# A change to a kernel

A Trainium2 kernel in Tile for eight cores. Each change is traced through the code before it is run; then its result is given, and at the end why.

## The inputs

From the reference program:

~~~python
D_MODEL = 1024
BATCH = 1
SEQ = 256
DEPTH = 2
HEAD_DIM = 64
HY_WIDTH = D_MODEL // 2
HY_ORDER = 2
HY_FILT_HIDDEN = 64
HY_POS_BANDS = 16
HY_EMB = 1 + 2 * HY_POS_BANDS
HY_FAST_DECAY_PCT = 0.3
HY_SLOW_DECAY_PCT = 1.5
HY_DECAY_TARGET = 1e-2
WINDOWS = (128, 512, 2048)
DILATIONS = (1, 4, 16)
N_GROUPS = 3
HEADS_PER_GROUP = 4
N_ATT_HEADS = N_GROUPS * HEADS_PER_GROUP
ATT_WIDTH = N_ATT_HEADS * HEAD_DIM
ATT_OUT = HEADS_PER_GROUP * HEAD_DIM
REL_BUCKETS = 32
REL_MAX_DISTANCE = 1024
D_FF = (8 * D_MODEL // 3) // 128 * 128
N_BRANCH = 2
IN_WIDTH = 3 * HY_WIDTH + 3 * ATT_WIDTH
EPS = 1e-6
NEG = -1e30
kernel_name = "hybrid_hyena_dilated_attn_macaron"
_first_inputs = setup_float32
_narrow_inputs = setup_float32
~~~

The reference program's inputs, by name, type and shape, before any split over the cores:

~~~text
x: bfloat16 [1, 256, 1024]
rel_bias: bfloat16 [32, 12]
ffn1_norm: bfloat16 [2, 1024]
ffn1_w_gate: bfloat16 [2, 1024, 2688]
ffn1_w_up: bfloat16 [2, 1024, 2688]
ffn1_w_down: bfloat16 [2, 2688, 1024]
mix_norm: bfloat16 [2, 1024]
w_in: bfloat16 [2, 1024, 3840]
w_gate: bfloat16 [2, 1024, 2048]
b_gate: bfloat16 [2, 2048]
hy_conv_w: bfloat16 [2, 3, 1536]
hy_conv_b: bfloat16 [2, 1536]
hy_filt_w1: bfloat16 [2, 33, 64]
hy_filt_b1: bfloat16 [2, 64]
hy_filt_w2: bfloat16 [2, 64, 64]
hy_filt_b2: bfloat16 [2, 64]
hy_filt_w3: bfloat16 [2, 64, 2048]
hy_skip: bfloat16 [2, 2, 512]
q_norm: bfloat16 [2, 64]
k_norm: bfloat16 [2, 64]
w_hy_proj: bfloat16 [2, 512, 1024]
w_at_proj: bfloat16 [2, 256, 1024]
w_out: bfloat16 [2, 1024, 1024]
ffn2_norm: bfloat16 [2, 1024]
ffn2_w_gate: bfloat16 [2, 1024, 2688]
ffn2_w_up: bfloat16 [2, 1024, 2688]
ffn2_w_down: bfloat16 [2, 2688, 1024]
~~~

## The kernel

This version passes the check below.

~~~python
import math
import numpy as np
import concourse.bass as bass
from concourse import mybir
A3 = ("core_a", "core_b", "hbm")
BF = mybir.dt.bfloat16
F16 = mybir.dt.float16
F32 = mybir.dt.float32
AF = mybir.ActivationFunctionType
OP = mybir.AluOpType
AX = mybir.AxisListType
EPS = 1e-6
NEG = -1e30
LAG = 3
FILL = (4, 6, 3)
ASC = 2.0 ** -6
GSC = 2.0 ** -5
def input_shard_spec():
    return {
        "ffn1_w_gate": (None, None, A3), "ffn1_w_up": (None, None, A3), "ffn1_w_down": (None, A3, None),
        "ffn2_w_gate": (None, None, A3), "ffn2_w_up": (None, None, A3), "ffn2_w_down": (None, A3, None),
        "w_hy_proj": (None, None, A3), "w_at_proj": (None, None, A3), "w_out": (None, None, A3),
    }
def _perm():
    return np.concatenate([np.arange(0, 256, 2), np.arange(1, 256, 2)])
def _bucket(rel):
    rel = np.asarray(rel)
    n = np.abs(rel)
    nf = np.maximum(n, 1).astype(np.float32)
    large = 8 + (np.log(nf / np.float32(8)) / np.float32(math.log(128.0)) * np.float32(8)).astype(np.int32)
    large = np.minimum(large, 15)
    return np.where(rel > 0, 16, 0) + np.where(n < 8, n, large)
def _constants():
    tok = _perm()
    t = np.linspace(0.0, 1.0, 256, dtype=np.float32)
    w = np.float32(2.0 * math.pi / 256) * np.arange(256, dtype=np.float32)
    f = np.linspace(1e-4, 15, 16, dtype=np.float32)
    z = np.concatenate([t[:, None], np.cos(f[None] * w[:, None]), -np.sin(f[None] * w[:, None])], axis=1)
    zT = np.ascontiguousarray(z[tok].T.astype(np.float32))
    deltas = np.abs(np.linspace(math.log(1e-2) / 1.5, math.log(1e-2) / 0.3, 512, dtype=np.float32))
    dec = np.exp(-t[:, None].astype(np.float64) * deltas[None])
    dec2 = np.stack([dec, dec], 1)
    dec2[0, 1] = 0.0
    dec2 = dec2[tok].reshape(2, 128, 2, 512).transpose(1, 0, 2, 3)
    th = np.pi * (2 * np.arange(256)[None, :] + 1) * tok[:, None] / 512.0
    c, s = np.cos(th), -np.sin(th)
    fw = np.stack([c[:, :128], c[:, 128:], s[:, :128], s[:, 128:]], 1)
    fwd = fw.reshape(2, 128, 4, 128).transpose(1, 0, 2, 3)
    inv = fw.transpose(2, 1, 0)
    oh = np.zeros((33, 5, 256), np.float32)
    for ci, (g, sh) in enumerate([(0, -1), (0, 0), (0, 1), (1, 0), (2, 0)]):
        for u in range(255):
            d = 2 * (u - 127) + sh
            ok = abs(d) <= 64 if g == 0 else (d % (4 if g == 1 else 16) == 0)
            if ok:
                oh[int(_bucket(d)), ci, u] = 1.0
            else:
                oh[32, ci, u] = 1.0
        oh[32, ci, 255] = 1.0
    eye = np.eye(128, dtype=np.float32)
    up = np.zeros((128, 128), np.float32)
    dn = np.zeros((128, 128), np.float32)
    for i in range(127):
        up[i, i + 1] = 1.0
        dn[i + 1, i] = 1.0
    msk = np.zeros((64, 6, 8), np.float32)
    for i, j in enumerate((2, 4, 1, 3, 5)):
        for c in range(8):
            msk[j * 8 + c, i, c] = 1.0
    return dict(msk=msk.astype(np.float16), zT=zT, dec=np.ascontiguousarray(dec2.astype(np.float16)),
                fwd=np.ascontiguousarray(fwd.astype(np.float16)), inv=np.ascontiguousarray(inv.astype(np.float16)),
                oh=np.ascontiguousarray(oh.reshape(33, 1280)).astype(np.float16),
                eye=np.ascontiguousarray(np.stack([eye, up, dn], 1)).astype(np.float16))
def kernel(tc, ins, outs):
    nc = tc.nc
    out = outs[0]
    pid = nc.partition_id()
    par = pid % 2
    omp = (pid + 1) % 2
    hd = pid // 2
    cst = {k: nc.inline_tensor(v, name="cst_" + k) for k, v in _constants().items()}
    V, S, G, T, SY = nc.vector, nc.scalar, nc.gpsimd, nc.tensor, nc.sync
    with tc.sbuf_pool(name="pers", bufs=1) as P, tc.sbuf_pool(name="work", bufs=2) as W, \
            tc.psum_pool(name="ps", bufs=8) as PSP, tc.tile_pool(name="dr", bufs=1, space=bass.MemoryType.DRAM) as DR:
        su_cm = tc.sbuf_pool(name="setup", bufs=1)
        SU = su_cm.__enter__()
        def ps(shape, dt=F32):
            return PSP.tile(shape, dt, name="ps", tag="ps")
        loads = []
        deferring = [False]
        def load(out, in_, lag=LAG):
            if deferring[0]:
                queue.append(lambda: load_now(out, in_, lag))
            else:
                load_now(out, in_, lag)
        def load_now(out, in_, lag):
            ins_ = pin(SY.dma_start(out=out, in_=in_))
            if lag == 6:
                return
            if len(loads) >= lag:
                tc.add_manual_dep(ins_.ins, loads[-lag].name,
                                  mybir.DependencyInfo(mybir.DependencyClass.Sync, mybir.DependencyReason.DATA), reason="pace")
            loads.append(ins_.ins)
        queue = []
        def flush(n, after=None):
            first = True
            for _ in range(min(n, len(queue))):
                queue.pop(0)()
                if first and after is not None:
                    tc.add_manual_dep(loads[-1], after.ins.name,
                                      mybir.DependencyInfo(mybir.DependencyClass.Sync, mybir.DependencyReason.DATA), reason="pace")
                first = False
        def pin(i):
            return tc.keep_in_program_order(i)
        S.preload_act_table_set("silu_and_others")
        nhalf = P.tile([128, 1], F32, name="nhalf")
        pin(V.memset(nhalf[:], -0.5))
        ones = P.tile([128, 512], BF, name="ones")
        V.memset(ones[:], 1.0)
        pw = ps([128, 512])
        for n in range(8):
            T.matmul(pw[:], ones[:, 0:128], ones[:], start=True, stop=True)
        def RSQ(o, i):
            G.tensor_tensor(o, i, nhalf[:].to_broadcast(list(i.shape)), OP.pow)
        xt = SU.tile([128, 2, 1024], BF, name="xt")
        xo = SU.tile([128, 2, 128], BF, name="xo")
        xsrc = ins["x"][0].rearrange("(i b) f -> i b f", b=2)
        for b in range(2):
            SY.dma_start(out=xt[:, b], in_=xsrc[:, b])
        eyes = P.tile([128, 3, 128], F16, name="eyes")
        SY.dma_start(out=eyes[:], in_=cst["eye"][:])
        eye, sup, sdn = eyes[:, 0, :], eyes[:, 1, :], eyes[:, 2, :]
        FW = {}
        for l in range(2):
            for n in ("ffn1", "ffn2"):
                if (n, l) == ("ffn2", 1):
                    FW[n, l] = FW["ffn1", 0]
                    continue
                FW[n, l] = (P.tile([128, 8, 2, 336], BF, name=f"{n}gu{l}"), P.tile([128, 2, 1024], BF, name=f"{n}da{l}"),
                            P.tile([80, 1024], BF, name=f"{n}db{l}"))
        rowsa = SU.tile([16, 128], BF, name="rowsa")
        SY.dma_start(out=rowsa[:], in_=ins["ffn1_norm"].rearrange("l (k p) -> (l k) p", p=128))
        zT = SU.tile([33, 256], F32, name="zT")
        load(zT[:], cst["zT"][:])
        w1b = SU.tile([33, 2, 64], BF, name="w1b")
        load(w1b[:], ins["hy_filt_w1"].rearrange("l k h -> k l h"), 6)
        w2b = SU.tile([128, 64], BF, name="w2b")
        load(w2b[:], ins["hy_filt_w2"].rearrange("l k h -> (l k) h"), 6)
        load(FW["ffn1", 0][0][:, :, 0, :], ins["ffn1_w_gate"][0].rearrange("(k p) f -> p k f", p=128))
        fb = SU.tile([128, 2], BF, name="fb")
        load(fb[:, 0:1], ins["hy_filt_b1"].rearrange("l (h o) -> (l h) o", o=1), 6)
        load(fb[:, 1:2], ins["hy_filt_b2"].rearrange("l (h o) -> (l h) o", o=1), 6)
        oh = SU.tile([33, 1280], F16, name="oh")
        load(oh[:], cst["oh"][:], 6)
        tab = SU.tile([33, 3], BF, name="tab")
        V.memset(tab[32:33, :], NEG)
        load(tab[0:32, :], ins["rel_bias"].rearrange("r (g h) -> r g h", h=4)[:, :, bass.ds(hd, 1)], 6)
        w3b = SU.tile([128, 4, 64], BF, name="w3b")
        load(w3b[:], ins["hy_filt_w3"].rearrange("l k (q c) -> (l k) q c", q=4)[:, :, bass.ds(pid * 64, 64)], 6)
        dec = SU.tile([128, 4, 64], F16, name="dec")
        load(dec[:], cst["dec"].rearrange("p b d c -> p (b d) c")[:, :, bass.ds(pid * 64, 64)], 6)
        load(FW["ffn1", 0][0][:, :, 1, :], ins["ffn1_w_up"][0].rearrange("(k p) f -> p k f", p=128))
        rows = SU.tile([64, 128], BF, name="rows")
        V.memset(rows[:], 0.0)
        rowix = {}
        r = 0
        for n in ("ffn1_norm", "mix_norm", "ffn2_norm"):
            SY.dma_start(out=rows[r:r + 16, :], in_=ins[n].rearrange("l (k p) -> (l k) p", p=128))
            for l in range(2):
                rowix[n, l] = r + 8 * l
            r += 16
        def load_gu(n, l, split):
            gu = FW[n, l][0]
            for j, w in enumerate(("gate", "up")):
                src = ins[f"{n}_w_{w}"][l].rearrange("(k p) f -> p k f", p=128)
                st = 8 // split
                for q in range(split):
                    load(gu[:, q * st:(q + 1) * st, j, :], src[:, q * st:(q + 1) * st])
        def load_d(n, l, split):
            gu, da, db = FW[n, l]
            d = ins[f"{n}_w_down"][l]
            if split == 1:
                load(da[:], d[0:256, :].rearrange("(j p) f -> p j f", p=128))
            else:
                for j in range(2):
                    load(da[:, j], d[j * 128:(j + 1) * 128, :])
            load(db[:], d[256:336, :])
        wi = [P.tile([128, 8, 768], BF, name=f"wi{l}") for l in range(2)]
        wgt = [P.tile([128, 8, 256], BF, name=f"wgt{l}") for l in range(2)]
        why = [P.tile([64, 8, 128], BF, name=f"why{l}") for l in range(2)]
        wat = [P.tile([64, 4, 128], BF, name=f"wat{l}") for l in range(2)]
        wo = [P.tile([128, 8, 128], BF, name=f"wo{l}") for l in range(2)]
        def load_wi(l, idx):
            src = ins["w_in"][l].rearrange("(k p) f -> p k f", p=128)
            cols = []
            for t in (0, 1, 2):
                cols.append((t * 512, pid * 64))
            for (t, g) in ((1, 0), (2, 0), (0, 0), (0, 1), (0, 2), (1, 1), (1, 2), (2, 1), (2, 2)):
                cols.append((1536 + t * 768 + g * 256, hd * 64))
            for i in idx:
                base, dyn = cols[i]
                load(wi[l][:, :, i * 64:(i + 1) * 64], src[:, :, base:base + 512 if i < 3 else base + 256][:, :, bass.ds(dyn, 64)])
        def load_wg(l, ts=(0, 1)):
            gsrc = ins["w_gate"][l].rearrange("(k p) f -> p k f", p=128)
            for t in ts:
                for q in range(2):
                    load(wgt[l][:, q * 4:q * 4 + 4, t * 128:(t + 1) * 128],
                         gsrc[:, q * 4:q * 4 + 4, t * 1024:(t + 1) * 1024][:, :, bass.ds(pid * 128, 128)])
        def load_wp(l):
            load(wat[l][:], ins["w_at_proj"][l].rearrange("(c p) f -> p c f", p=64))
            load(why[l][:], ins["w_hy_proj"][l].rearrange("(c p) f -> p c f", p=64))
            src = ins["w_out"][l].rearrange("(k p) f -> p k f", p=128)
            for q in range(2):
                load(wo[l][:, q * 4:q * 4 + 4], src[:, q * 4:q * 4 + 4])
        rowix["bg", 0] = r
        SY.dma_start(out=rows[r:r + 4, :], in_=ins["b_gate"].rearrange("l (t f) -> (l t) f", t=2)[:, bass.ds(pid * 128, 128)])
        r += 4
        for n in ("q_norm", "k_norm"):
            rowix[n] = r
            SY.dma_start(out=rows[r:r + 2, 0:64], in_=ins[n][:, :])
            r += 2
        SY.dma_start(out=xo[:], in_=xsrc[:, :, bass.ds(pid * 128, 128)])
        msk = SU.tile([64, 6], F16, name="msk")
        SY.dma_start(out=msk[:], in_=cst["msk"][:, :, bass.ds(pid, 1)].rearrange("p j o -> p (j o)"))
        load_d("ffn1", 0, 1)
        crow = SU.tile([1, 22, 64], BF, name="crow")
        cbrow = P.tile([1, 6, 64], BF, name="cbrow")
        load(crow[:, 0:18, :], ins["hy_conv_w"].rearrange("l a (t c) -> (l a t) c", t=3).unsqueeze(0)[:, :, bass.ds(pid * 64, 64)], 6)
        load(crow[:, 18:22, :], ins["hy_skip"].rearrange("l o c -> (l o) c").unsqueeze(0)[:, :, bass.ds(pid * 64, 64)], 6)
        load(cbrow[:], ins["hy_conv_b"].rearrange("l (t c) -> (l t) c", t=3).unsqueeze(0)[:, :, bass.ds(pid * 64, 64)], 6)
        fwd = P.tile([128, 2, 4, 128], F16, name="fwd")
        load(fwd[:], cst["fwd"][:])
        load_wi(0, (3, 4, 0, 1, 2, 5, 6, 7, 8, 9, 10, 11))
        inv = P.tile([128, 4, 256], F16, name="inv")
        onesd = P.tile([128, 1], BF, name="onesd")
        V.memset(onesd[:], 1.0 / 1024)
        eyeb = P.tile([128, 128], BF, name="eyeb")
        V.tensor_copy(eyeb[:], eye)
        RS = 0.5 / ASC
        NS = 42
        xg = {i: P.tile([128, 2, 8, 128], F16, name=f"xg{i}") for i in range(1, 4)}
        xg[4], xg[5] = xg[1], xg[2]
        ssg = {i: P.tile([128, 2, 8], F32, name=f"ssg{i}") for i in range(1, 6)}
        a2 = {}
        for i in range(4):
            a2[i] = P.tile([128, 2, 8, 128], F16, name=f"a2{i}") if i < 2 else a2[i - 2]
        hyr = P.tile([64, 8, 256], F16, name="hyr")
        atr = P.tile([64, 8, 128], F16, name="atr")
        yg = P.tile([128, 2, 8, 128], F16, name="yg")
        og = xg[3][:].bitcast(BF)
        shared = [t[:] for t in [xg[1], xg[2], xg[3]] + list(ssg.values()) + [a2[0], a2[1], hyr, atr, yg]]
        cc_cm = tc.collective(replica_groups=[list(range(8))], shared_outs=shared, sems=NS)
        cc = cc_cm.__enter__()
        nsem = [0]
        def bcast(dst, src, acq, **kw):
            s = cc.sems[nsem[0]]
            nsem[0] += 1
            inc = cc.remote_dma_broadcast_einops(dst, src, remote_sem=s, **kw)
            cc.wait_inc(s, inc, acquire=[acq])
        gt = P.tile([128, 2, 4, 256], F16, name="gt")
        hT = SU.tile([128, 2, 8, 128], F16, name="hT")
        h0s = []
        for b in range(2):
            ss = SU.tile([128, 1], F32, name="ss0", bufs=2)
            S.activation(gt[:, b].bitcast(BF).rearrange("p r f -> p (r f)"), xt[:, b, :], AF.Square, accum_out=ss[:])
            V.tensor_scalar(ss[:], ss[:], 1.0 / 1024, EPS, OP.mult, OP.add)
            RSQ(ss[:], ss[:])
            h0 = SU.tile([128, 1024], F16, name="h0", bufs=2)
            V.tensor_scalar_mul(h0[:], xt[:, b, :], ss[:])
            h0s.append(h0)
        pca = ps([128, 16], BF)
        T.transpose(pca[:], rowsa[:], eyeb[0:16, 0:16])
        g0 = SU.tile([128, 16], F32, name="g0")
        V.tensor_copy(g0[:], pca[:])
        for b in range(2):
            pt = ps([128, 8, 128], F16)
            for k in range(8):
                T.transpose(pt[:, k, :], h0s[b][:, k * 128:(k + 1) * 128], eye)
            V.tensor_tensor(hT[:, b, 0:6], pt[:, 0:6], g0[:, 0:6].unsqueeze(2).to_broadcast([128, 6, 128]), OP.mult)
            for k in (6, 7):
                S.activation(hT[:, b, k], pt[:, k], AF.Copy, scale=g0[:, k:k + 1])
        pw = ps([128, 512])
        for n in range(4):
            pin(T.matmul(pw[:], ones[:, 0:128], ones[:], start=True, stop=True))
        bgh = P.tile([128, 4], F32, name="bgh")
        gqk = P.tile([128, 2, 2], F32, name="gqk")
        gcur = P.tile([128, 5, 3], F32, name="gcur")
        xres = P.tile([128, 256], F32, name="xres")
        xrg = P.tile([128, 256], F32, name="xrg")
        def setup_cols():
            i0 = rowix["bg", 0]
            V.tensor_scalar_mul(bgh[:], colv[:, i0:i0 + 4], 0.5)
            for t, n in enumerate(("q_norm", "k_norm")):
                V.tensor_scalar_mul(gqk[:, :, t], colv[:, rowix[n]:rowix[n] + 2], 0.125 if t == 0 else 1.0)
            pown = ps([128, 6])
            sel = SU.tile([64, 128], BF, name="sel")
            V.tensor_copy(sel[:], rows[:])
            T.matmul(pown[:], sel[:], msk[:], start=True, stop=True)
            for q, sc in enumerate((GSC, GSC * RS, GSC * 0.5)):
                V.tensor_scalar_mul(gcur[:, :, q], pown[:, 0:5], sc)
            for b in range(2):
                pt = ps([128, 128], BF)
                T.transpose(pt[:], xo[:, b, :], eyeb[:])
                V.tensor_copy(xres[:, b * 128:(b + 1) * 128], pt[:])
            V.tensor_scalar_mul(xrg[:], xres[:], gcur[:, 0, 0:1])
        def send_x(i, b, pr, scale, q, wm=0):
            bs = slice(b * 128, (b + 1) * 128)
            x16 = W.tile([128, 128], F16, name="x16")
            ev = V.scalar_tensor_tensor(x16[:], pr[:], gcur[:, i - 1, q:q + 1], xrg[:, bs], OP.mult, OP.add)
            bcast(xg[i][:, b], x16[:], xg[i][:, b], repeat="R p f -> S p R f")
            flush({(2, 1): 8, (3, 0): 2, (3, 1): 4, (4, 0): 2, (4, 1): 99}.get((i, b), 0), ev)
            V.scalar_tensor_tensor(xres[:, bs], pr[:], scale, xres[:, bs], OP.mult, OP.add)
            sq = W.tile([128, 128], BF, name="sq")
            S.activation(sq[:], xres[:, bs], AF.Square)
            pm = ps([128, 1])
            T.matmul(pm[:], sq[:], onesd[:], start=True, stop=True)
            if wm:
                warm(sq[:], wm)
            sc = W.tile([128, 1], F32, name="sc")
            V.tensor_copy(sc[:], pm[:])
            bcast(ssg[i][:, b], sc[:], ssg[i][:, b], repeat="R p f -> S p (R f)")
            if i < 5:
                S.activation(xrg[:, bs], xres[:, bs], AF.Copy, scale=gcur[:, i, 0:1])
        def reduce_x(fi, b, i, wm=0):
            pr = ps([128, 128])
            for R in range(8):
                T.matmul(pr[:], eye, a2[fi][:, b, R, :], start=(R == 0), stop=(R == 7))
            send_x(i, b, pr, RS, 1, wm)
        def bcast_row(col, dst, mul):
            dgn = W.tile([128, 128], F16, name="dgn")
            V.tensor_scalar(dgn[:], eye, col, mul, OP.mult, OP.mult)
            pb = ps([128, 128])
            T.matmul(pb[:], ones[:, 0:128], dgn[:], start=True, stop=True)
            V.tensor_copy(dst, pb[:])
        def norm_col(i, b):
            ms = W.tile([128, 1], F32, name="ms")
            V.reduce_sum(ms[:], ssg[i][:, b], AX.X)
            V.tensor_scalar(ms[:], ms[:], EPS, None, OP.add)
            RSQ(ms[:], ms[:])
            return ms
        BL = ((0, 128), (128, 128), (256, 80))
        class FF:
            def __init__(self, n, l, b, fi, rhs, norm=None):
                self.w = FW[n, l]
                self.b, self.fi, self.rhs, self.norm = b, fi, rhs, norm
                self.pg = {}
                self.rb = None
                self.act = W.tile([128, 3, 128], F16, name="act")
            def gu(self, j, qs=(0, 1)):
                o, m = BL[j]
                if j not in self.pg:
                    self.pg[j] = ps([128, 2, 128])
                pg = self.pg[j]
                for q in qs:
                    for k in range(8):
                        T.matmul(pg[0:m, q, :], self.w[0][:, k, q, o:o + m], self.rhs[:, k, :], start=(k == 0), stop=(k == 7))
            def col(self):
                self.ms = norm_col(*self.norm)
            def bc(self):
                self.rb = W.tile([128, 128], F32, name="rb")
                bcast_row(self.ms[:], self.rb[:], 1.0 / GSC)
            def acts(self, j):
                o, m = BL[j]
                pg, rb, act = self.pg[j], self.rb, self.act
                s = W.tile([128, 128], F16, name="s")
                if rb is None:
                    S.activation(s[0:m], pg[0:m, 0, :], AF.Silu)
                    V.scalar_tensor_tensor(act[0:m, j, :], pg[0:m, 1, :], ASC, s[0:m], OP.mult, OP.mult)
                else:
                    gr = W.tile([128, 128], F16, name="gr")
                    ur = W.tile([128, 128], F16, name="ur")
                    V.tensor_tensor(gr[0:m], pg[0:m, 0, :], rb[0:m], OP.mult)
                    S.activation(s[0:m], gr[0:m], AF.Silu)
                    V.scalar_tensor_tensor(ur[0:m], pg[0:m, 1, :], ASC, rb[0:m], OP.mult, OP.mult)
                    V.tensor_tensor(act[0:m, j, :], s[0:m], ur[0:m], OP.mult)
            def down(self, act_only=False):
                _, da, db = self.w
                act = self.act
                part = W.tile([128, 8, 128], F16, name="part")
                for hf in range(2):
                    pd = ps([128, 4, 128])
                    for o in range(4):
                        c = (hf * 4 + o) * 128
                        for j in range(2):
                            T.matmul(pd[:, o, :], da[:, j, c:c + 128], act[:, j, :], start=(j == 0), stop=False)
                        T.matmul(pd[:, o, :], db[:, c:c + 128], act[0:80, 2, :], start=False, stop=True)
                    if hf == 0 or act_only:
                        S.activation(part[:, hf * 4:hf * 4 + 4, :], pd[:], AF.Copy)
                    else:
                        ev = V.tensor_copy(part[:, 4:8, :], pd[:])
                bcast(a2[self.fi][:, self.b], part[:], a2[self.fi][:, self.b], rearrange="R p S f -> S p R f")
                if self.fi in (1, 2):
                    flush(3 if self.fi == 2 else 2, ev)
        def table(name):
            tc.keep_in_program_order(S.preload_act_table_set(name))
        def warm(stat, n):
            pw = ps([128, 512])
            for _ in range(n):
                T.matmul(pw[0:stat.shape[1], :], stat, ones[0:stat.shape[0], :], start=True, stop=True)
        cvw = [P.tile([128, 3, 192], F16, name=f"cw{l}") for l in range(2)]
        bt = P.tile([128, 512], BF, name="bt")
        def filters():
            w1f = SU.tile([33, 2, 64], F32, name="w1f")
            V.tensor_copy(w1f[:], w1b[:])
            w2f = SU.tile([128, 64], F32, name="w2f")
            V.tensor_copy(w2f[:], w2b[:])
            fbf = SU.tile([128, 2], F32, name="fbf")
            V.tensor_copy(fbf[:], fb[:])
            MAG = 12582912.0
            def sin_of(pm, bias, dst):
                a = SU.tile([128, 256], F32, name="sa")
                nn = SU.tile([128, 256], F32, name="sn")
                V.tensor_scalar(a[:], pm[:], bias, None, OP.add)
                V.tensor_scalar(nn[:], a[:], 1.0 / (2 * math.pi), MAG, OP.mult, OP.add)
                V.tensor_scalar(nn[:], nn[:], MAG, -2 * math.pi, OP.subtract, OP.mult)
                V.tensor_tensor(a[:], a[:], nn[:], OP.add)
                V.tensor_scalar(a[:], a[:], 3.14159, -3.14159, OP.min, OP.max)
                S.activation(dst, a[:], AF.Sin)
            pm = ps([128, 256])
            for l in range(2):
                T.matmul(pm[l * 64:(l + 1) * 64, :], w1f[:, l, :], zT[:], start=True, stop=True)
            h1 = SU.tile([128, 256], F32, name="h1")
            sin_of(pm, fbf[:, 0:1], h1[:])
            yield
            pm2 = ps([128, 256])
            for l in range(2):
                q = slice(l * 64, (l + 1) * 64)
                T.matmul(pm2[q, :], w2f[q, :], h1[q, :], start=True, stop=True)
            h2 = SU.tile([128, 256], F16, name="h2")
            sin_of(pm2, fbf[:, 1:2], h2[:])
            yield
            kd = SU.tile([128, 2, 2, 2, 2, 64], F16, name="kd")
            for l in range(2):
                q = slice(l * 64, (l + 1) * 64)
                for tb in range(2):
                    pk = ps([128, 4, 64])
                    T.matmul(pk[:].rearrange("p a c -> p (a c)"), h2[q, tb * 128:(tb + 1) * 128], w3b[q].rearrange("p a c -> p (a c)"), start=True, stop=True)
                    for o in range(2):
                        V.tensor_tensor(kd[:, tb, :, l, o, :], pk[:, o * 2:o * 2 + 2, :], dec[:, tb * 2:tb * 2 + 2], OP.mult)
            sqk = SU.tile([128, 2, 2, 2, 2, 64], BF, name="sqk")
            S.activation(sqk[:], kd[:], AF.Square)
            yield
            pss = ps([128, 2])
            for hf in range(2):
                n = 0
                for tb in range(2):
                    for d in range(2):
                        (pin if n == 0 else (lambda x: x))(T.matmul(pss[:, hf:hf + 1], sqk[:, tb, d, hf].rearrange("p o c -> p (o c)"), ones[:, 0:1], start=(n == 0), stop=(n == 3)))
                        n += 1
            rsc = SU.tile([128, 2], F32, name="rsc")
            V.tensor_scalar(rsc[:], pss[:], EPS, None, OP.add)
            RSQ(rsc[:], rsc[:])
            yield
            pmn = SU.tile([128, 2, 2, 256], F16, name="pmn")
            kf = kd[:].rearrange("p t d l o c -> p t d (l o c)")
            V.tensor_tensor(pmn[:, 0], kf[:, :, 0, :], kf[:, :, 1, :], OP.add)
            V.tensor_tensor(pmn[:, 1], kf[:, :, 0, :], kf[:, :, 1, :], OP.subtract)
            rs = SU.tile([128, 256], F32, name="rs")
            for hf in range(2):
                bcast_row(rsc[:, hf:hf + 1], rs[:, hf * 128:(hf + 1) * 128], 1.0 / 256)
            skb = SU.tile([128, 256], F32, name="skb")
            for n0, n1 in ((0, 512), (512, 1024), (1024, 1408)):
                pb = ps([128, 512])
                T.matmul(pb[:, 0:n1 - n0], ones[0:1, 0:128], crow[:].rearrange("p a c -> p (a c)")[:, n0:n1], start=True, stop=True)
                for l in range(2):
                    a, e = max(n0, l * 576), min(n1, l * 576 + 576)
                    if a < e:
                        S.activation(cvw[l][:].rearrange("p a c -> p (a c)")[:, a - l * 576:e - l * 576], pb[:, a - n0:e - n0], AF.Copy)
                if n1 == 1408:
                    V.tensor_scalar_mul(skb[:], pb[:, 1152 - n0:1408 - n0], 1.0 / 256)
            yield
            for fbk in range(4):
                pf = ps([128, 256])
                ri = fbk // 2
                for tb in range(2):
                    T.matmul(pf[:], fwd[:, tb, fbk, :], pmn[:, ri, tb, :], start=(tb == 0), stop=(tb == 1))
                if ri == 0:
                    V.tensor_tensor(gt[:, 0, fbk, :], pf[:], rs[:], OP.mult)
                    V.tensor_tensor(gt[:, 0, fbk, :], gt[:, 0, fbk, :], skb[:], OP.add)
                    S.activation(gt[:, 0, fbk + 2, :], gt[:, 0, fbk, :], AF.Copy)
                else:
                    V.tensor_tensor(gt[:, 1, fbk - 2, :], pf[:], rs[:], OP.mult)
                    S.activation(gt[:, 1, fbk, :], gt[:, 1, fbk - 2, :], AF.Copy, scale=-1.0)
            yield
        def bias_table():
            trep = SU.tile([128, 1280], BF, name="trep")
            for n, (n0, n1, g) in enumerate(((0, 512, 0), (512, 768, 0), (768, 1024, 1), (1024, 1280, 2))):
                pb = ps([128, 512])
                T.matmul(pb[:, 0:n1 - n0], tab[:, g:g + 1].to_broadcast([33, 128]), oh[:, n0:n1], start=True, stop=True)
                if n % 2:
                    V.tensor_copy(trep[:, n0:n1], pb[:, 0:n1 - n0])
                else:
                    S.activation(trep[:, n0:n1], pb[:, 0:n1 - n0], AF.Copy)
            scr = DR.tile([128 * 1280], BF, name="scr")
            pin(SY.dma_start(out=scr[:].rearrange("(p f) -> p f", p=128), in_=trep[:]))
            return scr
        def bias_load(scr):
            fl = scr[0:128 * 1279].rearrange("(i w) -> i w", w=1279)
            pin(SY.dma_start(out=bt[:, 0:256].rearrange("p (a w) -> p a w", a=2),
                        in_=fl[:, bass.ds(omp * 256 + 127, 512)].rearrange("p (a w) -> p a w", a=2)[:, :, 0:128]))
            for c in (3, 4):
                d = pin(SY.dma_start(out=bt[:, (c - 1) * 128:c * 128], in_=fl[:, c * 256 + 127:c * 256 + 255]))
            return d
        def fill(n):
            if n:
                pw = ps([128, 512])
                for _ in range(n):
                    pin(T.matmul(pw[:], ones[:, 0:128], ones[:], start=True, stop=True))
        def mixer(l, i, MX, early, kv_first):
            X = xg[i]
            wiw, wgw = wi[l], wgt[l]
            pkv = ps([128, 2, 128])
            phy = ps([128, 2, 192])
            def kvhy(b):
                for k in range(8):
                    T.matmul(phy[:, b, :], X[:, b, k, :], wiw[:, k, 0:192], start=(k == 0), stop=(k == 7))
                for k in range(8):
                    T.matmul(pkv[:, b, :], X[:, b, k, :], wiw[:, k, 192:320], start=(k == 0), stop=(k == 7))
            if kv_first:
                kvhy(0)
                early()
            else:
                early()
                kvhy(0)
            xp = MX.tile([128, 8, 128], F16, name="xp", bufs=1)
            V.tensor_copy(xp[:], X[:, bass.ds(par, 1)].rearrange("p o k t -> p (o k) t"))
            kvhy(1)
            mst = MX.tile([128, 2], F32, name="mst", bufs=1)
            V.reduce_sum(mst[:], ssg[i][:], AX.X)
            V.tensor_scalar(mst[:], mst[:], EPS, GSC * GSC, OP.add, OP.mult)
            rt = MX.tile([128, 2], F32, name="rt", bufs=1)
            S.activation(rt[:], mst[:], AF.Ln)
            S.activation(rt[:], rt[:], AF.Exp, scale=-0.5)
            mo = MX.tile([128, 2], F32, name="mo", bufs=1)
            V.tensor_copy(mo[:, 0:1], mst[:, bass.ds(par, 1)])
            eo = MX.tile([128, 3], F32, name="eo", bufs=1)
            V.tensor_scalar_mul(eo[:, 0:1], mo[:, 0:1], EPS)
            V.tensor_scalar_mul(eo[:, 1:3], mst[:], EPS)
            qsq = MX.tile([128, 7, 64], F32, name="qsq", bufs=1)
            ssq = MX.tile([128, 7], F32, name="ssq", bufs=1)
            rq = MX.tile([128, 7], F32, name="rq", bufs=1)
            qk = MX.tile([128, 7, 64], F16, name="qk", bufs=1)
            pow_ = ps([128, 448])
            for k in range(8):
                T.matmul(pow_[:], xp[:, k, :], wiw[:, k, 320:768], start=(k == 0), stop=(k == 7))
            hp = MX.tile([128, 2, 192], F16, name="hp", bufs=1)
            for b in range(2):
                pin(S.activation(hp[:, b, :], phy[:, b, :], AF.Copy, scale=rt[:, b:b + 1]))
            hw = MX.tile([128, 3, 2, 192], F16, name="hw", bufs=1)
            for tap in range(3):
                pin(V.tensor_tensor(hw[:, tap], hp[:], cvw[l][:, tap:tap + 1, :].to_broadcast([128, 2, 192]), OP.mult))
            pin(S.activation(qsq[:, 5:7, :], pkv[:, :, 0:64], AF.Square))
            pin(V.reduce_sum(ssq[:, 5:7], qsq[:, 5:7], AX.X))
            V.scalar_tensor_tensor(rq[:, 5:7], ssq[:, 5:7], 1.0 / 64, eo[:, 1:3], OP.mult, OP.add)
            pin(V.tensor_copy(mo[:, 1:2], rt[:, bass.ds(par, 1)]))
            dgs = []
            for b in range(2):
                dgn = W.tile([128, 128], F16, name="dgn")
                pin(V.tensor_scalar_mul(dgn[:], eye, rt[:, b:b + 1]))
                dgs.append(dgn)
            pin(S.activation(qsq[:, 0:5, :], pow_[:, 0:320].rearrange("p (h d) -> p h d", d=64), AF.Square))
            pin(V.reduce_sum(ssq[:, 0:5], qsq[:, 0:5], AX.X))
            pin(V.tensor_scalar(rq[:, 0:5], ssq[:, 0:5], 1.0 / 64, eo[:, 0:1], OP.mult, OP.add))
            pin(S.activation(rq[:], rq[:], AF.Ln))
            pin(S.activation(rq[:], rq[:], AF.Exp, scale=-0.5))
            pin(V.tensor_tensor(qk[:, 5:7, :], pkv[:, :, 0:64], rq[:, 5:7].unsqueeze(2).to_broadcast([128, 2, 64]), OP.mult))
            pin(V.tensor_tensor(qk[:, 0:5, :], pow_[:, 0:320].rearrange("p (h d) -> p h d", d=64), rq[:, 0:5].unsqueeze(2).to_broadcast([128, 5, 64]), OP.mult))
            pc = ps([128, 2, 192])
            for b in range(2):
                mats = [(eye, hw[:, 1, b]), (eye, hw[:, 2, 1] if b == 0 else hw[:, 0, 0]), (sup, hw[:, 0, 1]) if b == 0 else (sdn, hw[:, 2, 0])]
                pin(T.matmul(pc[:, b, :], ones[0:1, 0:128], cbrow[:, l * 3:l * 3 + 3].rearrange("p a c -> p (a c)"), start=True, stop=False))
                for n, (m, rr) in enumerate(mats):
                    T.matmul(pc[:, b, :], m, rr, start=False, stop=(n == 2))
            pbr = ps([128, 256])
            for b in range(2):
                pin(T.matmul(pbr[:, b * 128:(b + 1) * 128], ones[:, 0:128], dgs[b][:], start=True, stop=True))
            psc = ps([128, 512])
            pin(T.matmul(psc[:], eyeb[:], bt[:], start=True, stop=False, skip_group_check=True))
            pgt = {}
            def gates(t):
                pg = ps([128, 2, 128])
                for b in range(2):
                    for k in range(8):
                        pin(T.matmul(pg[:, b, :], wgw[:, k, t * 128:(t + 1) * 128], X[:, b, k, :], start=(k == 0), stop=(k == 7)))
                pgt[t] = pg
            if l == 1:
                gates(1)
            hc = MX.tile([128, 2, 192], F16, name="hc", bufs=1)
            pin(S.activation(hc[:], pc[:], AF.Copy))
            pt = ps([64, 7, 128], F16)
            for j in (5, 6, 0, 1, 2, 3, 4):
                pin(T.transpose(pt[:, j, :], qk[:, j, :], eye))
            qt = MX.tile([64, 7, 128], F16, name="qt", bufs=1)
            pin(V.tensor_scalar_mul(qt[:, 0:3, :], pt[:, 0:3, :], gqk[0:64, l, 0:1]))
            pin(V.tensor_scalar_mul(qt[:, 3:4, :], pt[:, 3:4, :], gqk[0:64, l, 1:2]))
            pin(S.activation(qt[:, 4:7, :], pt[:, 4:7, :], AF.Copy, scale=gqk[0:64, l, 1:2]))
            def dft(z):
                pu = ps([128, 4, 64])
                for fbk in range(4):
                    for b in range(2):
                        pin(T.matmul(pu[:, fbk, :], fwd[:, b, fbk, :], z[:, b, :], start=(b == 0), stop=(b == 1)))
                return pu
            def mulf(pu, o):
                tt = MX.tile([128, 2, 4, 64], F16, name="tt", bufs=2)
                c0 = (l * 2 + o) * 64
                for n in range(2):
                    pin(V.tensor_tensor(tt[:, n], pu[:], gt[:, n, :, c0:c0 + 64], OP.mult))
                return tt
            def idft(tt):
                pv = ps([128, 2, 64])
                for b in range(2):
                    bs = slice(b * 128, (b + 1) * 128)
                    n = 0
                    for tn in range(2):
                        for fbk in range(4):
                            fi = fbk if tn == 0 else (fbk + 2) % 4
                            pin(T.matmul(pv[:, b, :], inv[:, fi, bs], tt[:, tn, fbk, :], start=(n == 0), stop=(n == 7)))
                            n += 1
                return pv
            def gate(pv, o):
                zn = MX.tile([128, 2, 64], F16, name="zn", bufs=2)
                pin(V.tensor_tensor(zn[:], pv[:], hc[:, :, 64 * (o + 1):64 * (o + 2)], OP.mult))
                return zn[:]
            z = hc[:, :, 0:64]
            pu = dft(z)
            pin(T.matmul(psc[:, 256:384], qt[:, 1, :], qt[:, 3, :], start=False, stop=False, skip_group_check=True))
            pin(T.matmul(psc[:, 384:512], qt[:, 2, :], qt[:, 4, :], start=False, stop=False, skip_group_check=True))
            pin(T.matmul(psc[:, 0:256], qt[:, 0, :], qt[:, 5:7, :].rearrange("p a t -> p (a t)"), start=False, stop=True, skip_group_check=True))
            tt = mulf(pu, 0)
            if l == 1:
                gates(0)
            nm = MX.tile([128, 1], F32, name="nm", bufs=1)
            pin(V.tensor_reduce(nm[:], psc[:], AX.X, OP.max, negate=True))
            pv = idft(tt)
            pr = MX.tile([128, 512], F16, name="pr", bufs=1)
            den = MX.tile([128, 1], F32, name="den", bufs=1)
            pin(S.activation(pr[:], psc[:], AF.Exp, bias=nm[:], accum_out=den[:]))
            vv = MX.tile([128, 4, 64], F16, name="vv", bufs=1)
            pin(S.activation(vv[:, 2:4, :], pow_[:, 320:448].rearrange("p (h d) -> p h d", d=64), AF.Copy, scale=mo[:, 1:2]))
            for b in range(2):
                pin(S.activation(vv[:, b, :], pkv[:, b, 64:128], AF.Copy, scale=rt[:, b:b + 1]))
            z = gate(pv, 0)
            pin(V.reciprocal(den[:], den[:]))
            dg = MX.tile([128, 128], F16, name="dg", bufs=1)
            pin(V.tensor_scalar_mul(dg[:], eye, den[:]))
            pu = dft(z)
            ppt = ps([128, 4, 128])
            for j in range(4):
                pin(T.matmul(ppt[:, j, :], pr[:, j * 128:(j + 1) * 128], dg[:], start=True, stop=True))
            tt = mulf(pu, 1)
            prt = MX.tile([128, 4, 128], F16, name="prt", bufs=1)
            pin(S.activation(prt[:], ppt[:], AF.Copy))
            pv = idft(tt)
            pya = ps([64, 128])
            for j in range(4):
                pin(T.matmul(pya[:], vv[:, j, :], prt[:, j, :], start=(j == 0), stop=(j == 3)))
            ya = MX.tile([64, 128], F16, name="ya", bufs=1)
            pin(S.activation(ya[:], pya[:], AF.Copy))
            bcast(atr[:], ya[:], atr[:], repeat="R p f -> S p R f")
            table("silu_and_others")
            z = gate(pv, 1)
            pz = ps([64, 2, 128], F16)
            for b in range(2):
                pin(T.transpose(pz[:, b, :], z[:, b, :], eye))
            zt = MX.tile([64, 256], F16, name="zt", bufs=1)
            ev = pin(V.tensor_copy(zt[:], pz[:].rearrange("p b t -> p (b t)")))
            bcast(hyr[:], zt[:], hyr[:], repeat="R p f -> S p R f")
            flush(2, ev)
            if l == 0:
                gates(1)
                gates(0)
            rbm = MX.tile([128, 256], F32, name="rbm", bufs=1)
            pin(V.tensor_copy(rbm[:], pbr[:]))
            tg = MX.tile([128, 2, 256], F32, name="tg", bufs=1)
            for t in (1, 0):
                V.tensor_tensor(tg[:, t, :], pgt[t][:].rearrange("p b t -> p (b t)"), rbm[:], OP.mult)
                S.activation(tg[:, t, :], tg[:, t, :], AF.Tanh, bias=bgh[:, l * 2 + t:l * 2 + t + 1], scale=0.5)
            fill(FILL[0] if l == 1 else 0)
            pat = ps([128, 256])
            for h in range(4):
                pin(T.matmul(pat[:], wat[l][:, h, :], atr[:, 2 * h:2 * h + 2, :].rearrange("p a t -> p (a t)"), start=(h == 0), stop=(h == 3)))
            yb = MX.tile([128, 256], F32, name="yb", bufs=1)
            V.scalar_tensor_tensor(yb[:], tg[:, 1, :], 1.0, pat[:], OP.add, OP.mult)
            y16 = MX.tile([128, 256], F16, name="y16", bufs=1)
            for b in range(2):
                bs = slice(b * 128, (b + 1) * 128)
                phyo = ps([128, 128])
                for c in range(8):
                    pin(T.matmul(phyo[:], why[l][:, c, :], hyr[:, c, bs], start=(c == 0), stop=(c == 7)))
                ya2 = MX.tile([128, 128], F32, name="ya2", bufs=2)
                V.scalar_tensor_tensor(ya2[:], tg[:, 0, bs], 1.0, phyo[:], OP.add, OP.mult)
                ev = V.tensor_tensor(y16[:, bs], ya2[:], yb[:, bs], OP.add)
                bcast(yg[:, b], y16[:, bs], yg[:, b], repeat="R p f -> S p R f")
                if b:
                    flush(2, ev)
            fill(FILL[1])
            for b in range(2):
                px = ps([128, 128])
                for k in range(8):
                    pin(T.matmul(px[:], wo[l][:, k, :], yg[:, b, k, :], start=(k == 0), stop=(k == 7)))
                fill(FILL[2])
                send_x(i + 1, b, px, 0.5, 2)
        flt = filters()
        F = [FF("ffn1", 0, b, 0, hT[:, b]) for b in range(2)]
        next(flt)
        for j in range(3):
            F[0].gu(j, (0,))
        next(flt)
        for j in range(3):
            F[1].gu(j, (0,))
        for j in range(3):
            F[0].gu(j, (1,))
            F[0].acts(j)
        for j in range(3):
            F[1].gu(j, (1,))
            F[1].acts(j)
        F[0].down(True)
        pcol = ps([128, 64], BF)
        T.transpose(pcol[:], rows[:], eyeb[0:64, 0:64])
        colv = P.tile([128, 64], F32, name="colv")
        V.tensor_copy(colv[:], pcol[:])
        setup_cols()
        F[1].down()
        table("natural_log_exp_and_others")
        scr = bias_table()
        load(inv[:], cst["inv"][:])
        load_wg(0, (0,))
        bias_load(scr)
        load_wg(0, (1,))
        load_wp(0)
        next(flt)
        reduce_x(0, 0, 1, 0)
        next(flt)
        mx_cm = tc.sbuf_pool(name="mixp", bufs=1)
        MX = mx_cm.__enter__()
        def early0():
            reduce_x(0, 1, 1, 3)
            next(flt)
            next(flt)
            load_gu("ffn2", 0, 2)
            load_d("ffn2", 0, 2)
            load_gu("ffn1", 1, 2)
            deferring[0] = True
            load_d("ffn1", 1, 2)
            load_wi(1, (3, 4, 0, 1, 2, 5, 6, 7, 8, 9, 10, 11))
            load_wg(1)
            load_wp(1)
        mixer(0, 1, MX, early0, False)
        F = [FF("ffn2", 0, b, 1, xg[2][:, b], (2, b)) for b in range(2)]
        H = [FF("ffn1", 1, b, 2, xg[3][:, b], (3, b)) for b in range(2)]
        def first(f):
            f.gu(0)
            f.col()
            f.gu(1)
            f.bc()
            f.acts(0)
            f.acts(1)
            f.gu(2)
            f.acts(2)
        first(F[0])
        F[1].gu(0)
        F[1].col()
        F[0].down()
        F[1].gu(1)
        F[1].bc()
        F[1].acts(0)
        F[1].acts(1)
        F[1].gu(2)
        F[1].acts(2)
        reduce_x(1, 0, 3)
        F[1].down()
        H[0].gu(0)
        H[0].col()
        H[0].gu(1)
        reduce_x(1, 1, 3)
        H[0].bc()
        H[0].acts(0)
        H[0].acts(1)
        H[0].gu(2)
        H[0].acts(2)
        H[1].gu(0)
        H[1].col()
        H[0].down()
        H[1].gu(1)
        H[1].bc()
        H[1].acts(0)
        H[1].acts(1)
        H[1].gu(2)
        H[1].acts(2)
        reduce_x(2, 0, 4)
        H[1].down()
        table("natural_log_exp_and_others")
        load_gu("ffn2", 1, 2)
        load_d("ffn2", 1, 2)
        mixer(1, 4, MX, lambda: reduce_x(2, 1, 4), True)
        F = [FF("ffn2", 1, b, 3, xg[5][:, b], (5, b)) for b in range(2)]
        first(F[0])
        F[1].gu(0)
        F[1].col()
        F[0].down()
        F[1].gu(1)
        F[1].bc()
        F[1].acts(0)
        F[1].acts(1)
        F[1].gu(2)
        F[1].acts(2)
        eyr = P.tile([128, 128], F16, name="eyr")
        V.tensor_scalar_mul(eyr[:], eye, 1.0 / RS)
        osrc = out[0].rearrange("(i b) f -> i b f", b=2)
        def final(b):
            xl = W.tile([128, 128], F16, name="xl")
            V.tensor_copy(xl[:], xres[:, b * 128:(b + 1) * 128])
            po = ps([128, 128])
            T.matmul(po[:], xl[:], eyr[:], start=True, stop=False)
            for R in range(8):
                T.matmul(po[:], a2[3][:, b, R, :], eye, start=False, stop=(R == 7))
            ob = W.tile([128, 128], BF, name="ob")
            S.activation(ob[:], po[:], AF.Copy, scale=RS)
            bcast(og[:, b], ob[:], og[:, b], repeat="R p f -> S p R f")
        F[1].down()
        for b in range(2):
            final(b)
        cc_cm.__exit__(None, None, None)
        for b in range(2):
            SY.dma_start(out=osrc[:, b, :], in_=og[:, b].rearrange("p r f -> p (r f)"))
        mx_cm.__exit__(None, None, None)
        su_cm.__exit__(None, None, None)
~~~

## The check

Each version is built for the chip and then run in the instruction-level simulator with its race detector on. The run must end, and the outputs must be finite and agree with the reference within bounds. A version can fail by a data race, a semaphore race, a deadlock, NaN or inf, wrong values, a read of memory that it has not written, or a refusal by the build. The simulator fills memory that was never written with NaN and refuses most reads of bytes that still belong to an earlier tile. Tile gives a tile its slot at its first write; tiles of one tag take their slots in the order in which the code first writes them, while other ready work may be reordered; a deadlock over slots is found when the kernel is built.

## Change 1, to the kernel above

~~~diff
--- before.py
+++ after.py
@@ -436,10 +436,14 @@
                     pk = ps([128, 4, 64])
                     T.matmul(pk[:].rearrange("p a c -> p (a c)"), h2[q, tb * 128:(tb + 1) * 128], w3b[q].rearrange("p a c -> p (a c)"), start=True, stop=True)
                     for o in range(2):
-                        V.tensor_tensor(kd[:, tb, :, l, o, :], pk[:, o * 2:o * 2 + 2, :], dec[:, tb * 2:tb * 2 + 2], OP.mult)
+                        pin(V.tensor_tensor(kd[:, tb, :, l, o, :], pk[:, o * 2:o * 2 + 2, :], dec[:, tb * 2:tb * 2 + 2], OP.mult))
             sqk = SU.tile([128, 2, 2, 2, 2, 64], BF, name="sqk")
             S.activation(sqk[:], kd[:], AF.Square)
             yield
+            pmn = SU.tile([128, 2, 2, 256], F16, name="pmn")
+            kf = kd[:].rearrange("p t d l o c -> p t d (l o c)")
+            pin(V.tensor_tensor(pmn[:, 0], kf[:, :, 0, :], kf[:, :, 1, :], OP.add))
+            V.tensor_tensor(pmn[:, 1], kf[:, :, 0, :], kf[:, :, 1, :], OP.subtract)
             pss = ps([128, 2])
             for hf in range(2):
                 n = 0
@@ -448,13 +452,10 @@
                         (pin if n == 0 else (lambda x: x))(T.matmul(pss[:, hf:hf + 1], sqk[:, tb, d, hf].rearrange("p o c -> p (o c)"), ones[:, 0:1], start=(n == 0), stop=(n == 3)))
                         n += 1
             rsc = SU.tile([128, 2], F32, name="rsc")
-            V.tensor_scalar(rsc[:], pss[:], EPS, None, OP.add)
-            RSQ(rsc[:], rsc[:])
+            pin(V.tensor_scalar(rsc[:], pss[:], EPS, None, OP.add))
+            S.activation(rsc[:], rsc[:], AF.Ln)
+            S.activation(rsc[:], rsc[:], AF.Exp, scale=-0.5)
             yield
-            pmn = SU.tile([128, 2, 2, 256], F16, name="pmn")
-            kf = kd[:].rearrange("p t d l o c -> p t d (l o c)")
-            V.tensor_tensor(pmn[:, 0], kf[:, :, 0, :], kf[:, :, 1, :], OP.add)
-            V.tensor_tensor(pmn[:, 1], kf[:, :, 0, :], kf[:, :, 1, :], OP.subtract)
             rs = SU.tile([128, 256], F32, name="rs")
             for hf in range(2):
                 bcast_row(rsc[:, hf:hf + 1], rs[:, hf * 128:(hf + 1) * 128], 1.0 / 256)
@@ -486,7 +487,7 @@
             trep = SU.tile([128, 1280], BF, name="trep")
             for n, (n0, n1, g) in enumerate(((0, 512, 0), (512, 768, 0), (768, 1024, 1), (1024, 1280, 2))):
                 pb = ps([128, 512])
-                T.matmul(pb[:, 0:n1 - n0], tab[:, g:g + 1].to_broadcast([33, 128]), oh[:, n0:n1], start=True, stop=True)
+                pin(T.matmul(pb[:, 0:n1 - n0], tab[:, g:g + 1].to_broadcast([33, 128]), oh[:, n0:n1], start=True, stop=True))
                 if n % 2:
                     V.tensor_copy(trep[:, n0:n1], pb[:, 0:n1 - n0])
                 else:
@@ -728,19 +729,19 @@
         bias_load(scr)
         load_wg(0, (1,))
         load_wp(0)
-        next(flt)
-        reduce_x(0, 0, 1, 0)
+        reduce_x(0, 0, 1, 2)
         next(flt)
         mx_cm = tc.sbuf_pool(name="mixp", bufs=1)
         MX = mx_cm.__enter__()
         def early0():
-            reduce_x(0, 1, 1, 3)
+            reduce_x(0, 1, 1, 4)
+            next(flt)
             next(flt)
             next(flt)
             load_gu("ffn2", 0, 2)
             load_d("ffn2", 0, 2)
+            deferring[0] = True
             load_gu("ffn1", 1, 2)
-            deferring[0] = True
             load_d("ffn1", 1, 2)
             load_wi(1, (3, 4, 0, 1, 2, 5, 6, 7, 8, 9, 10, 11))
             load_wg(1)
~~~

### Trace

**1. The hunks.**
- Filters, third segment: the eight `kd` products gain `pin`. Buffers: `pk` (PSUM tag `ps`), `dec`, `kd`.
- Filters, fourth segment: `pmn` and `kf` move up, ahead of `pss`. The add is pinned and the subtract is not.
- `rsc`: the `tensor_scalar` is pinned. `RSQ` (GpSimd pow) becomes `Ln` then `Exp` with scale -0.5, in place on ScalarE.
- `bias_table`: four matmuls are pinned.
- Main sequence: one `next(flt)` before `reduce_x(0, 0, ...)` is dropped, and its warm count goes from 0 to 2.
- `early0`: warm count 3 to 4, a third `next(flt)`, and `deferring[0] = True` set before `load_gu("ffn1", 1, 2)`.

**2. Does the generator still run to its end?** `filters` yields after `h1`, `h2`, `sqk`, `rsc`, `skb` and the `gt` loop, so six times. The calls are now two among the first FF blocks, one after `reduce_x(0, 0, 1, 2)` and three in `early0`: six. The sixth call does all of the generator's `gt` writes. `mixer(0)` first reads `gt` in `mulf(pu, 0)` and `cvw` in `hw`, both traced after `early()`. The names are written before they are read.

**3. Moved `pmn`.** It reads `kd` through `kf`. `kd` is `[128, 2, 2, 2, 2, 64]`, and `kf[:, :, 0, :]` has shape `[128, 2, 256]`, the same as `pmn[:, 0]`. All of `kd` is written in segment three: l in 0..1, tb in 0..1, o in 0..1, with both d in each write. Segment four follows. `pmn` is read in segment six as `pmn[:, ri, tb, :]`, and both halves are written. Both inputs are F16 in SBUF from partition 0, so the operands are legal and no different-quadrant pair arises.

**4. Is the Ln/Exp pair sound?** `pin(V.tensor_scalar(rsc[:], pss[:], EPS, None, OP.add))` fills both columns, since `pss` gets column 0 and column 1 from hf = 0, 1. The arguments are sums of squares plus 1e-6, hence positive. At the floor, ln is about -13.8 and exp(6.9) is about 1000, which is finite. exp(-0.5 ln s) equals s to the power -0.5, the replaced value. The Trainium skill's ScalarE page puts exp at no worse than a few hundred ULP, around 2e-5 relative, far below the F16 rounding that follows.

As for the table: that page names `natural_log_exp_and_others` as holding both functions, and says a pass of the compiler back end loads the set before an activation that needs it. `table("natural_log_exp_and_others")` stands before `bias_table`. Could the later `table("silu_and_others")` come before this Ln? It is pinned behind the `ya` copy, which needs `prt`, `vv` and `pr`. The pinned chain also passes through `mulf`, which reads `gt`, which needs `rs`, which needs `rsc`. The switch back comes after.

The in-place ScalarE read-after-write on `rsc` is a tracked tile dependency, so Tile emits the wait. `bcast_row(rsc[:, hf:hf + 1], ...)` then reads on VectorE, likewise tracked.

**5. PSUM slots.** Eight slots serve tag `ps`. In `reduce_x(0, 0, 1, 2)` the first writes run `pr`, `pm`, `pw`, where `pw` is new: matmuls of `sq[:]` (`[128,128]` BF) with `ones` (`[128,512]` BF) into one bank. `pw` has no reader, so it is released after its last matmul. Then segment three takes four `pk` tiles in turn, each freed by two VectorE products.

In `early0`: `pr`, `pm`, `pw`, `pss`, two `pb` from `bcast_row`, three `pb`, four `pf`. Each has a reader directly behind it. `phy` and `pkv` are created before `early()`, but they take slots only at the first write, in `kvhy(0)` after it. So no long-lived tile is open while the fourth segment's tiles pass. In these segments, no slot is held by a tile whose reader needs a later tile.

**6. Can the added pins close a cycle?** Pinned TensorE order: the four warm matmuls, four bias matmuls, the two `n == 0` `pss` matmuls, then the mixer. Pinned VectorE order: the `nhalf` memset, eight `kd` products, the `pmn` add, `rsc`, then the mixer. Every data dependency of these points backward in code: the `kd` products need `pk`, `pk` needs `h2`, and `rsc` needs `pss`. Slot order also follows the code, and by step 5 no slot in these segments is held by a tile whose reader needs a later tile, so likely no loop forms.

Does the `pss` accumulation alter? Its group has a start in column 0 and then one in column 1 of the same bank. The Trainium skill's PSUM page warns that the second start clears the first group's bits. The eight matmuls stand in code with hf = 0 complete before hf = 1, all share the single input `sqk`, and the diff leaves these lines as they were. Column 0 should be complete when the bits are cleared.

**7. Deferred gate/up loads: is any weight read traced before its load?** Queue after `early0`: gu 2 × 2 = 4 (items 1-4), down 3 (5-7), wi 12 (8-19), wg 4 (20-23), wp 4 (24-27).

Flush totals:
- `hyr` 2, then `yg` b = 1 gives 4.
- `send_x(2, 0)` flushes 0 and (2,1) flushes 8, giving 12.
- `F[0].down` 14; (3,0) 16; `F[1].down` 18.

`H[0].gu(0)` comes next and needs items 1-4, which are already out. Then (3,1) gives 22, and `H[0].down` reads items 5-7 before its own flush of 3, giving 25. (4,0) gives 27, so the queue is empty. `H[1].down` finds nothing to pop.

`mixer(1, ..., True)` calls `kvhy(0)` before `early()`. It needs `wi[1]` columns 0-319, among items 8-19, which are out. The last seven ffn2 loads are queued before `mixer(1, ..., True)` and leave at (4,1) with 99, before the final FF.

**8. Pacing of the deferred loads.** The first popped load gains a wait on `ev`, the `zt` copy. That copy needs nothing from a later DMA on the SY queue: `wat[0]`, `why[0]`, `wo[0]` and the non-deferred ffn2 loads are all issued earlier. `loads[-lag]` with lag 3 is an earlier load. The destinations `FW["ffn1", 1]` are fresh tiles, so no reader has to be waited out.

**9. Setup space and collectives.** `rsc` is now first written after `mixp` opens, as `pmn`, `rs` and `skb` already were; no tile is added, so the total is unchanged. The number of `bcast` calls is unaltered, so `NS` still fits. The order of sends is unchanged as well: `reduce_x(0, 0)`, then `reduce_x(0, 1)`.

**10. Weighing.** No place leads to a fault. The riskiest access is `H[0].gu(0)` reading gate/up weights that are now deferred; the `flush(2, ev)` calls after `hyr` and `yg` put all four loads ahead of it. The remaining doubt is the builder's treatment of pins and table switches. The forecast is that the version passes.

Verdict before the run: it passes the check (chance of passing: 90 in 100).

### Result

The version passed the check.

## Why change 1 passed

A near version produced NaN or inf:

~~~text
concourse.bass_interp.WorkerFailure: Worker process crashed during simulation: 5 (exit code 1), 6 (exit code 1), 7 (exit code 1)
Worker 5 raised bass_rust.NonfiniteError: tt_839 has 1683 nonfinite elements, 20.54443359375%
(The other workers' errors are in this exception's `raised`, and on stderr.)
~~~

From that version to this one:

~~~diff
--- before.py
+++ after.py
@@ -738,4 +738,5 @@
             next(flt)
             next(flt)
+            next(flt)
             load_gu("ffn2", 0, 2)
             load_d("ffn2", 0, 2)
~~~

The riskiest part is the count of `next(flt)`. `filters` has six `yield`s and only its sixth segment fills `gt` with the spectra. The change drops one call before `reduce_x(0, 0, ...)` and adds one in `early0`, so the calls still number six, now placed as two, then one, then three. The third call in `early0` is traced before `mixer` reaches `mulf(pu, 0)`, which reads `gt`.

The near version lacks exactly that line: five calls, so the loop over `fbk` is never traced. The build does not object, and `gt` is not unwritten memory, because the setup uses it as scratch: `S.activation(gt[:, b].bitcast(BF)..., AF.Square, ...)` covers both halves. `mulf` would then multiply `pu` by bf16 squares read as F16, without the factors `1.0 / 256` and `rs`. The message names `tt_839` with 1683 nonfinite elements, and `tt` is the F16 product written there. Overflow of F16 is the likely way; the message does not say which call or which input. That explains a NaN or inf report rather than an unwritten read.

The deciding rule comes from the code: a generator's segment exists only if `next` reaches it. The moved `pmn` still follows all `kd` products, and the deferred gate/up loads leave the queue before `H[0].gu(0)`.

The trace in hindsight. The forecast was right. Step 2 decided it: six yields against 2 + 1 + 3 calls, the sixth writing `gt`. Step 7's queue recounts to 27 loads, with 18 flushed before `H[0].gu(0)`, as it says. Step 5 is false in "Each has a reader directly behind it": its list includes `pw`, which has no reader at all. The doubt left in step 10 about pins and table switches rested on no printed line; the pass settles it for the build and simulator, and no run on a chip is shown.

To carry over. When calls to a generator that emits a kernel in segments are moved, count yields against calls and check that the last segment precedes the first use of what it writes. A destination used earlier as scratch will hide a missing segment from an unwritten-read check.
